# A change to a kernel

A Trainium2 kernel in Tile. Each change is traced through the code before it is run; then its result is given, and at the end why.

## The inputs

From the reference program:

~~~python
D_MODEL = 1024
BATCH = 1
SEQ = 1024
DEPTH = 1
N_META = 16
BLOCK = 128
FRONT = BLOCK
BR_WIDTH = D_MODEL // 2
N_BRANCH = 4
HG_HEADS = 4
HG_DK = BR_WIDTH // HG_HEADS
SB_HEADS = 8
SB_DH = BR_WIDTH // SB_HEADS
POOL_WINDOWS = (2, 4, 8, 16)
POOL_GROUP = BR_WIDTH // len(POOL_WINDOWS)
CONV_WIDTH = 3
D_FF = 4 * D_MODEL
N_SPLIT = 11
IN_COLS = N_SPLIT * BR_WIDTH + N_BRANCH * D_MODEL
EPS = 1e-6
kernel_name = "hybrid_hgrn2_pool_stickbreak_shortconv"
F32 = jnp.float32
_drawn_inputs = setup_inputs
def setup_inputs(seed: int = 0) -> dict:
    key = jax.random.key(seed)
    ks = jax.random.split(key, 16)
    def nrm(k, shape, fan_in):
        return jax.random.normal(k, shape, F32) * (fan_in ** -0.5)
    def gain(k, shape, s=0.02):
        return 1.0 + s * jax.random.normal(k, shape, F32)
    return {
        "x": jax.random.normal(ks[0], (BATCH, SEQ, D_MODEL), F32),
        "meta_tokens": jax.random.normal(ks[1], (N_META, D_MODEL), F32),
        "lb_logits": 0.5 * jax.random.normal(ks[2], (DEPTH, BR_WIDTH), F32),
        "norm1_g": gain(ks[3], (DEPTH, D_MODEL)),
        "w_in": nrm(ks[4], (DEPTH, D_MODEL, IN_COLS), D_MODEL),
        "hg_norm_g": gain(ks[5], (DEPTH, BR_WIDTH)),
        "pool_w": nrm(ks[6], (DEPTH, len(POOL_WINDOWS), POOL_GROUP, POOL_GROUP), POOL_GROUP),
        "pool_scale": gain(ks[7], (DEPTH, BR_WIDTH), 0.1),
        "conv_w": nrm(ks[8], (DEPTH, CONV_WIDTH, BR_WIDTH), CONV_WIDTH),
        "w_branch": nrm(ks[9], (DEPTH, N_BRANCH, BR_WIDTH, D_MODEL), BR_WIDTH),
        "w_o": nrm(ks[10], (DEPTH, D_MODEL, D_MODEL), D_MODEL),
        "norm2_g": gain(ks[11], (DEPTH, D_MODEL)),
        "w_up": nrm(ks[12], (DEPTH, D_MODEL, D_FF), D_MODEL),
        "w_down": nrm(ks[13], (DEPTH, D_FF, D_MODEL), D_FF),
        "final_norm_g": gain(ks[14], (D_MODEL,)),
    }
def setup_inputs(seed=0):
    import zlib
    import numpy as np
    out = dict(_drawn_inputs(seed))
    spreads = {}
    factors = {'meta_tokens': 2.864,
     'norm1_g': 2.753,
     'hg_norm_g': 64.0,
     'norm2_g': 11.296,
     'final_norm_g': 8.246,
     'pool_scale': 4.47}
    for name, (base, spread) in spreads.items():
        noise = np.random.default_rng([zlib.crc32(name.encode()), seed]).standard_normal(out[name].shape)
        drawn = base * np.exp(spread * noise) if base else spread * noise
        out[name] = __import__('jax').numpy.asarray(drawn.astype(out[name].dtype))
    for name, factor in factors.items():
        out[name] = (out[name] * factor).astype(out[name].dtype)
    return out
~~~

## The kernel

This version passes the check below. Parts that the changes do not touch are left out, as marked.

~~~python
from contextlib import ExitStack
import numpy as np
import concourse.bass as bass
import concourse.tile as tile
from concourse import mybir
from concourse.masks import make_identity
from concourse._compat import with_exitstack
F32 = mybir.dt.float32
F32R = mybir.dt.float32r
BF16 = mybir.dt.bfloat16
U8 = mybir.dt.uint8
AF = mybir.ActivationFunctionType
ALU = mybir.AluOpType
P = 128
D = 1024
KD = D // P
T = 1024
NM = 16
L = T + NM
LP = -(-L // 64) * 64
NB = T // P
BW = 512
HEADS = 4
SBH = 8
DFF = 4096
NF = DFF // P
EPS = 1e-6
WINDOWS = (2, 4, 8, 16)
FILL = 1400
QCH = [(0, 512), (512, 512)]
KCH = [(0, 384), (384, 384), (768, 272)]
CCH = [(0, 384), (384, 384), (768, 258)]
FCH = [(0, 256), (256, 256), (512, 256), (768, 272)]
CT_HQ, CT_HF, CT_HI, CT_HG, CT_PV = 0, 4, 8, 12, 16
CT_SQ, CT_SK, CT_SV, CT_CH, CT_CB, CT_CC, CT_G = 20, 24, 28, 32, 36, 40, 44
V_HG, V_PS, V_CW, V_LB = 0, 4, 8, 20
LEVELS = (1, 2, 4, 8, 16, 32, 64)
@with_exitstack
def hybrid_trunk_kernel(ctx: ExitStack, tc: tile.TileContext, x_tok, metas, vecs, gains, w_in, w_br, w_pool,
                        w_o, w_up, w_dn, lvl_mask, out):
    nc = tc.nc
    def pool(name, bufs=1, side=None, stack=ctx):
        return stack.enter_context(tc.tile_pool(name=name, bufs=bufs, side=side, reuse_waits="tile"))
    const = pool("const")
    wst = pool("wst", 2)
    small = pool("small", 4)
    psum = ctx.enter_context(tc.tile_pool(name="psum", bufs=2, space=bass.MemoryType.PSUM))
    PSUM_BUFS = {"mm": 3, "z": 2, "tr": 2, "av": 1}
    dram = ctx.enter_context(tc.tile_pool(name="dram", bufs=1, space=bass.MemoryType.DRAM))
    serial = [0]
    def nm(s):
        serial[0] += 1
        return f"{s}_{serial[0]}"
    def bank(tag):
        return psum.tile([P, 512], F32, tag=tag, name=nm(tag), bufs=PSUM_BUFS[tag])
    def new(pl, shape, dt, tag, bufs=None):
        return pl.tile(shape, dt, tag=tag, name=nm(tag), **({} if bufs is None else {"bufs": bufs}))
    def split(hi, lo, src, eng=None, heng=None):
        if heng:
            heng.tensor_copy(hi, src)
        else:
            nc.scalar.copy(hi, src)
        (eng or nc.vector).tensor_sub(lo, src, hi.bitcast(F32))
# ... lines 64 to 72 left out
    vec = new(const, [P, 24], F32, "vec")
    def load_w(src, kt=KD, pl=wst, sfx="", eng=None, heng=None):
        raw = new(pl, [P, kt, P], F32, "raw" + sfx)
        nc.sync.dma_start(raw, src)
        hi = new(pl, [P, kt, P], F32R, "hi" + sfx)
        lo = new(pl, [P, kt, P], F32R, "lo" + sfx)
        split(hi, lo, raw, eng, heng)
        return hi, lo
    def mm3(ps, lhs, rhs, first, last):
        lh, ll = lhs
        rh, rl = rhs
        nc.tensor.matmul(ps, lh, rh, start=first, stop=False)
        nc.tensor.matmul(ps, lh, rl, start=False, stop=False)
        nc.tensor.matmul(ps, ll, rh, start=False, stop=last)
    def rstd_of(ssq, n, bias=None):
        rows = ssq.shape[0]
        s = new(small, [P, 3], F32, "st")
        m, w, t = (s[:rows, i:i + 1] for i in range(3))
        bias = eps4[:rows] if bias is None else bias
        nc.scalar.activation(t, ssq, AF.Sqrt, scale=4.0 / n, bias=bias)
        nc.vector.tensor_scalar(m, ssq, -4.0 / n, bias, op0=ALU.mult, op1=ALU.subtract)
        nc.vector.reciprocal(w, t)
        nc.vector.scalar_tensor_tensor(t, w, m, w, op0=ALU.mult, op1=ALU.mult)
        nc.vector.scalar_tensor_tensor(w, t, 3.0, w, op0=ALU.add, op1=ALU.mult)
        return w
    def sum_sq(src, junk):
        s = new(small, [P, 1], F32, "ssq", 6)[:src.shape[0]]
        nc.scalar.activation(junk, src, AF.Square, accum_out=s)
        return s
    def turn_T(h, rows, dst_hi, dst_lo, c0):
        for i in range(2):
            ps = bank(("tr", "z")[i]).rearrange("p (k t) -> p k t", k=4)[:, :, :rows]
            for k in range(4):
                nc.tensor.transpose(ps[:, k, :], h[:, (4 * i + k) * P:(4 * i + k + 1) * P], ident[:rows, :rows])
            sl = (slice(None), slice(4 * i, 4 * i + 4), slice(c0, c0 + rows))
            split(dst_hi[sl], dst_lo[sl], ps)
    br_dram = dram.tile([4, 4, P, T], F32, name="br_dram")
    gate_dram = dram.tile([4, KD, P, T], F32, name="gate_dram")
    x1_dram = dram.tile([NB, P, D], F32, name="x1_dram")
    FS = 4
    act_dram = dram.tile([FS, P, T], F32, name="act_dram")
    sum_dram = dram.tile([(NF - FS) // 2, 4, P, 7, P], F32, name="sum_dram")
# ... lines 115 to 120 left out
    def project_chunk(w, c0, n):
        ps = bank("mm")[:, :n]
        for k in range(KD):
            mm3(ps, (w[0][:, k, :], w[1][:, k, :]), (h_hi[:, k, c0:c0 + n], h_lo[:, k, c0:c0 + n]), k == 0,
                k == KD - 1)
        return ps
    def project(ct, chunks):
        w = load_w(w_in[ct])
        for c0, n in chunks:
            yield c0, n, project_chunk(w, c0, n)
    def project_steps(ct, chunks, put):
        w = load_w(w_in[ct])
        for c0, n in chunks:
            ps = bank("mm")[:, :n]
            for k in range(KD):
                mm3(ps, (w[0][:, k, :], w[1][:, k, :]), (h_hi[:, k, c0:c0 + n], h_lo[:, k, c0:c0 + n]), k == 0,
                    k == KD - 1)
                if k < KD - 1:
                    yield 3 * n
            put(c0, n, ps)
            yield 3 * n
# ... lines 142 to 147 left out
        def put_c(c0, n, ps):
            nc.scalar.copy(c[:, c0:c0 + n], ps)
        def put_h(c0, n, ps):
            nc.vector.tensor_mul(c[:, c0:c0 + n], c[:, c0:c0 + n], ps)
        def put_b(c0, n, ps):
            nc.vector.tensor_mul(y[:, c0:c0 + n], y[:, c0:c0 + n], ps)
# ... lines 154 to 160 left out
    def conv_tile(i):
        for _ in conv_steps(i):
            pass
    with ExitStack() as st:
        pl = pool("attn", 1, None, st)
        VW = (NB + 1) * P
# ... lines 167 to 171 left out
        A, B = slice(0, 64), slice(64, 128)
# ... lines 173 to 175 left out
        def clear():
            for i, t in enumerate(kls):
                nc.gpsimd.memset(t[sides[i % 2][1]].bitcast(F32), 0.0)
            for t in vvs:
                nc.gpsimd.memset(t[:, NB, :].bitcast(F32), 0.0)
        def tokens_load(grp):
            tiles = []
            for b in grp:
                rows = P if b < NB else NM
                xt = new(loc, [P, L], F32, "ab"[b % 2])[:, :D]
                nc.sync.dma_start(xt[:rows], x_tok[b] if b < NB else metas)
                tiles.append((b, rows, xt[:rows]))
            return tiles
        def tokens_norm(tiles):
            h = new(pl, [P, NB + 1, 2 * P], F32, "at_h" if tiles[0][0] % 4 else "at_l").rearrange("p a b -> p (a b)")
            hs = [h[:rows, i * D:(i + 1) * D] for i, (_, rows, _) in enumerate(tiles)]
            for (b, rows, x), hh in zip(tiles, hs):
                if b % 2 and b > 1:
                    nc.gpsimd.tensor_mul(hh, x, g1[:rows])
                    nc.scalar.mul(hh, hh, rstd_of(sum_sq(x, junk[:rows]), D))
                else:
                    y = rstd_of(sum_sq(x, hh), D)
                    nc.vector.scalar_tensor_tensor(hh, x, y, g1[:rows], op0=ALU.mult, op1=ALU.mult)
            return [(b, rows, hh) for (b, rows, _), hh in zip(tiles, hs)]
        def tokens_T(normed):
            for b, rows, hh in normed:
                turn_T(hh, rows, h_hi, h_lo, b * P)
        class Pair:
            def __init__(self, pr):
                self.pr = pr
                self.qs, self.kh = ([new(pl, [P, w], F32R, tag, 4) for _ in range(2)]
                                    for w, tag in ((T, "qs"), (LP, "kh")))
                self.kl = kls[pr % 2 * 2:pr % 2 * 2 + 2]
                self.vt = new(loc, [P, L], F32, "a")
            def put_q(self, c0, n, ps):
                cs = slice(c0, c0 + n)
                for q, (own, oth) in zip(self.qs, sides):
                    nc.scalar.copy(q[own, cs], ps[own])
                    nc.vector.tensor_sub(q[oth, cs], ps[own], q[own, cs].bitcast(F32))
            def put_k(self, c0, n, ps):
                cs = slice(c0, c0 + n)
                for kh, kl, (own, oth) in zip(self.kh, self.kl, sides):
                    nc.scalar.copy(kh[own, cs], ps[own])
                    nc.scalar.copy(kh[oth, cs], ps[own])
                    nc.vector.tensor_sub(kl[own, cs], ps[own], kh[own, cs].bitcast(F32))
            def put_v(self, c0, n, ps):
                nc.scalar.copy(self.vt[:, c0:c0 + n], ps)
            def project(self):
                yield from project_steps(CT_SQ + self.pr, QCH, self.put_q)
                yield from project_steps(CT_SK + self.pr, KCH, self.put_k)
                yield from project_steps(CT_SV + self.pr, KCH, self.put_v)
            def values(self):
                self.vv = vvs
                self.br = new(loc, [P, L], F32, "b")[:, :T]
                for b0 in range(0, NB + 1, 4):
                    nb = min(4, NB + 1 - b0)
                    rows = P if b0 < NB else NM
                    ps = bank("tr").rearrange("p (b c) -> p b c", c=P)[:rows, :nb]
                    for b in range(nb):
# ... lines 235 to 241 left out
        class Step:
            def __init__(self, pair, e, j):
                self.pair, self.e, self.j, self.n = pair, e, j, L - j * P
            def scores(self, i):
                n, e, j, pair = self.n, self.e, self.j, self.pair
                cw = n if n <= 512 else -(-n // (64 * -(-n // 512))) * 64
                sg, kp = self.sg, _ = sig[i % 2], keep[i % 2]
                lhs = pair.qs[e][:, j * P:(j + 1) * P]
                for c0 in range(0, n, cw):
                    w = min(cw, n - c0)
                    z = bank("z")[:, :w]
                    ks = slice(j * P + c0, j * P + c0 + w)
                    nc.tensor.matmul(z, lhs, pair.kh[e][:, ks], start=True, stop=False)
                    nc.tensor.matmul(z, lhs, pair.kl[e][:, ks], start=False, stop=True)
                    w1 = min(w, n - 1 - c0)
                    nc.scalar.activation(kp[:, c0 + 1:c0 + 1 + w1], z[:, :w1], AF.Sigmoid, scale=-0.125)
# ... lines 258 to 266 left out
            def turn(self, at):
                j, jj = self.j, self.j % 2
                per = -(-(NB + 1 - j) // -(-(NB + 1 - j) // 4))
                for b0 in range(0, NB + 1 - j, per):
                    nb = min(per, NB + 1 - j - b0)
                    ps = bank("tr").rearrange("p (b c) -> p b c", c=P)[:, :nb]
                    for b in range(nb):
                        nc.tensor.transpose(ps[:, b, :], self.sg[:, (b0 + b) * P:(b0 + b + 1) * P], ident)
                    dst = (slice(None), slice(j + b0, j + b0 + nb), slice(jj * P, (jj + 1) * P))
                    split(at[0][dst], at[1][dst], ps)
                    yield True
            def combine(self, at):
# ... lines 279 to 282 left out
                for i, b in enumerate(order):
                    w = P if b == 2 * g else 2 * P
                    for a in at:
                        nc.tensor.matmul(av[:, :w], pair.vv[e][:, b, :], a[:, b, :w], start=i == 0 and a is at[0],
# ... lines 287 to 298 left out
        pairs = [Pair(0)]
        wk = load_w(w_in[CT_SK], eng=nc.vector, heng=nc.vector)
        wv = load_w(w_in[CT_SV], eng=nc.gpsimd)
        loads += [tokens_load(g) for g in grps[1:2]]
        clear()
# ... lines 304 to 321 left out
        steps, fill, owed, at, fresh = [], iter(()), 0, None, None
        NS = SBH * NB
        def spend(cols):
            while cols > 0:
                c = next(fill, None)
                if c is None:
                    return 0
                cols -= c
            return cols
        for i in range(NS + 2):
            parts, z, r = [], iter(()), i % (2 * NB)
            if i < NS:
                if r == 0:
# ... lines 335 to 337 left out
                    if i + 2 * NB < NS:
                        pairs.append(Pair(pair.pr + 1))
                        fill = pairs[-1].project()
                    else:
                        fill = conv_steps(0)
                z = steps[i].scores(i)
# ... lines 344 to 360 left out
    def pool_values(gi):
        v = new(loc, [P, L], F32, "a")
        for c0, n, ps in project(CT_PV + gi, KCH):
            nc.scalar.copy(v[:, c0:c0 + n], ps)
        return v
    def pool_diff(p2, gi, v):
        win = WINDOWS[gi]
        cur, step, n = v, 1, L
        while step < win:
            n -= step
            nxt = new(loc, [P, L], F32, "b") if step == 1 else cur
            nc.vector.tensor_add(nxt[:, :n], cur[:, :n], cur[:, step:n + step])
            cur, step = nxt, 2 * step
        nc.vector.scalar_tensor_tensor(v[:, :T], cur[:, :T], 1.0 / win, v[:, :T], op0=ALU.mult,
                                       op1=ALU.subtract)
# ... lines 376 to 378 left out
    def pool_map(p2, gi, u):
        pw = load_w(w_pool[gi], 1, p2, "_pl")
        br = new(p2, [P, T], F32, "br")
        for c0, w in QCH:
            cs = slice(c0, c0 + w)
            ps = bank("z")
            mm3(ps, (pw[0][:, 0, :], pw[1][:, 0, :]), (u[0][:, cs], u[1][:, cs]), True, True)
            nc.scalar.activation(br[:, cs], ps, AF.Copy, scale=vec[:, V_PS + gi:V_PS + gi + 1])
        nc.sync.dma_start(br_dram[1, gi], br)
    with ExitStack() as st:
# ... lines 389 to 406 left out
        def column_sums(ps, w, src, eng):
            sh, sl = new(pl, [P, 512], F32R, "sqh", 2), new(pl, [P, 512], F32R, "sql", 2)
            split(sh, sl, src, eng)
            nc.tensor.matmul(ps, w, sh, start=True, stop=False)
            nc.tensor.matmul(ps, w, sl, start=False, stop=True)
# ... lines 412 to 422 left out
        for hd in range(HEADS):
# ... lines 424 to 441 left out
            def to_tokens(dst, src):
                for b0 in range(0, NB + 1, 4):
                    nb = min(4, NB + 1 - b0)
                    rows = P if b0 < NB else NM
                    ps = bank("tr").rearrange("p (b c) -> p b c", c=P)[:rows, :nb]
                    for b in range(nb):
                        c0 = (b0 + b) * P
                        nc.tensor.transpose(ps[:, b, :], src[:, c0:c0 + rows], ident)
                    nc.scalar.copy(dst[:rows, b0:b0 + nb, :], ps)
# ... lines 451 to 461 left out
            for li, h in enumerate(LEVELS):
                ln = L if h <= 8 else T
                def pairs(a, n=ln):
                    return a[:, :n].rearrange("p (b t j) -> p b t j", t=2, j=h)
# ... lines 466 to 469 left out
                if li == 0:
                    nc.gpsimd.tensor_mul(xv[:, :, 1, :], kv[:, :, 1, :], xv[:, :, 0, :])
                    column_sums(ps, unit, xv[:, :, 1, :], nc.vector)
                else:
                    nc.vector.tensor_mul(xv[:, :, 1, :], kv[:, :, 1, :], pairs(g, T)[:, :, 1, :])
                for c in range(NB if li else 0):
                    xc = x[:, c * P:(c + 1) * P]
                    low = xc.rearrange("p (b t j) -> p b t j", t=2, j=h)[:, :, 0, :]
                    if h < 32:
                        nc.tensor.matmul(ps[:, c * 64:(c + 1) * 64], xc, low, start=True, stop=True)
                    else:
                        for r in range(h, P, 2 * h):
                            nc.tensor.matmul(ps[r:r + h, c * h:(c + 1) * h], xc[:, r:r + h], xc[:, r - h:r],
                                             start=True, stop=True)
                dst = sT.rearrange("p c t -> p (c t)").rearrange("p (b t j) -> p b t j", t=2, j=h)[:, :, 0, :]
                if h < 32:
                    nc.vector.copy_predicated(dst, masks[:, li, :].rearrange("p (b j) -> p b j", j=h),
                                              ps.rearrange("p (b j) -> p b j", j=h))
                else:
                    for r in range(h, P, 2 * h):
                        nc.scalar.copy(sT[r:r + h, :, r - h:r], ps[r:r + h, :NB * h].rearrange("p (c j) -> p c j", j=h))
# ... lines 491 to 499 left out
            S = new(pl, [P, NB, P], F32, "S")
# ... lines 501 to 534 left out
    def strassen_prep(pl, hi, lo, th, tl, k):
        t1, t4, t2, t3 = (new(pl, [P, 512], F32, tag, 2) for tag in ("eh", "el", "eh", "el"))
        (h11, l11), (h12, l12), (h21, l21), (h22, l22) = (
            tuple(a[:, kk, c0:c0 + 512].bitcast(F32) for a in (hi, lo))
            for kk, c0 in ((k, 0), (k, 512), (k + 4, 0), (k + 4, 512)))
        def apart(dst, b, a, spare):
            nc.vector.tensor_sub(dst, b[0], a[0])
            nc.vector.tensor_sub(spare, b[1], a[1])
            nc.vector.tensor_add(dst, dst, spare)
        def less(dst, b, t):
            nc.vector.tensor_sub(dst, b[0], t)
            nc.vector.tensor_add(dst, dst, b[1])
        apart(t1, (h12, l12), (h11, l11), t4)
        split(th[0][:, k, :], tl[0][:, k, :], t1)
        less(t2, (h22, l22), t1)
        split(th[1][:, k, :], tl[1][:, k, :], t2)
        apart(t3, (h22, l22), (h12, l12), t4)
        split(th[2][:, k, :], tl[2][:, k, :], t3)
        less(t4, (h21, l21), t2)
        split(th[3][:, k, :], tl[3][:, k, :], t4)
    def reserve(pl, *tags):
        for tag, n, shape in tags:
            for _ in range(n):
                new(pl, [P, shape], F32, tag, n)
    STRASSEN_TAGS = (("go", 3, T), ("cc", 3, 512), ("sf", 2, D), ("sh", 2, D), ("sl", 2, D), ("eh", 2, 512),
                     ("el", 2, 512))
    def t_blocks(pl):
        t = {}
        for w, i in (("h", 0), ("h", 1), ("h", 2), ("l", 0), ("l", 1), ("l", 2), ("h", 3), ("l", 3)):
            t[w, i] = new(pl, [P, 4, 512], F32R, f"t{w}{i}")
        return [t["h", i] for i in range(4)], [t["l", i] for i in range(4)]
    def strassen_load(pl, src_a, src_b):
# ... lines 567 to 582 left out
        eh, el = new(pl, [P, 4, P], F32R, "eh", 2), new(pl, [P, 4, P], F32R, "el", 2)
        split(eh, el, a22)
        return {1: (ah[:, 0:4], al[:, 0:4]), 2: (ah[:, 4:8], al[:, 4:8]), 3: (s34h[:, 1], s34l[:, 1]), 4: (eh, el),
                5: (s12h[:, 0], s12l[:, 0]), 6: (s12h[:, 1], s12l[:, 1]), 7: (s34h[:, 0], s34l[:, 0])}
    def strassen_run(pl, lhs, hi, lo, th, tl, put, ahead, tail=None):
        def blk(k0, c0):
            return hi[:, k0:k0 + 4, c0:c0 + 512], lo[:, k0:k0 + 4, c0:c0 + 512]
        rhs = {1: blk(0, 0), 2: blk(4, 0), 3: blk(4, 512), 4: (th[3], tl[3]), 5: (th[0], tl[0]), 6: (th[1], tl[1]),
               7: (th[2], tl[2])}
        def prod(ps, i, fresh):
            for k in range(4):
                for n, (x, y) in enumerate(((0, 0), (0, 1), (1, 0))):
                    nc.tensor.matmul(ps, lhs[i][x][:, k, :], rhs[i][y][:, k, :], start=fresh and k == 0 and n == 0,
                                     stop=k == 3 and n == 2, skip_group_check=not fresh)
        def keep_copy(ps):
            c = new(pl, [P, 512], F32, "cc", 3)
            nc.scalar.copy(c, ps)
            return c
        al_, be, ga = bank("mm"), bank("z"), bank("tr")
        prod(al_, 1, True)
        c1 = keep_copy(al_)
        prod(be, 5, True)
        c5 = keep_copy(be)
        nxt = ahead()
        prod(al_, 6, False)
        c2 = keep_copy(al_)
        prod(ga, 2, True)
        put(0, 0, ga, c1)
        prod(al_, 7, False)
        put(1, 1, al_, c5)
        if tail is None:
            prod(be, 3, False)
            put(0, 1, be, c2)
            prod(al_, 4, False)
            put(1, 0, al_, None)
        else:
            c7 = keep_copy(al_)
            de = bank("av")
            prod(de, 4, True)
            put(1, 0, de, c7)
            tail()
            prod(be, 3, False)
            put(0, 1, be, c2)
        return nxt
    tstack = ctx.enter_context(ExitStack())
    tpool = pool("tblk", 1, "right", tstack)
    th, tl = t_blocks(tpool)
    with ExitStack() as st:
        p2 = pool("prep", 1, None, st)
        u = None
        for k in range(4):
            strassen_prep(p2, h_hi, h_lo, th, tl, k)
            if k % 2 == 0:
                conv_tile(1 + k // 2)
            v = pool_values(k)
            if k:
                pool_map(p2, k - 1, u)
            u = pool_diff(p2, k, v)
        for i, _ in enumerate(conv_steps(3)):
            if i == 3 * KD:
                pool_map(p2, 3, u)
    lstack.close()
    with ExitStack() as st:
        p2 = pool("gates", 1, None, st)
        reserve(p2, *STRASSEN_TAGS)
        order = (2, 0, 1, 3)
        parts = {}
        def load_branch_w(i, dt):
            raw = new(p2, [P, 4, P], F32, "cc", 3)
            nc.sync.dma_start(raw, w_br[order[i], dt])
            wb = new(p2, [P, 4, P], F32R, "eh", 2), new(p2, [P, 4, P], F32R, "el", 2)
            split(*wb, raw)
            return wb
        def load_branch(i):
            bh, bl = [], []
            for k in range(4):
                if k == 1:
                    parts[i, 0] = load_branch_w(i, 0)
                raw = new(wst, [P, T], F32, "raw") if i == 0 and k < 2 else new(p2, [P, T], F32, "sf", 2)
                nc.sync.dma_start(raw, br_dram[order[i], k])
                bh.append(new(brp, [P, T], F32R, "b_hi", 6))
                bl.append(new(brp, [P, T], F32R, "b_lo", 6))
                split(bh[k], bl[k], raw)
            parts[i] = bh, bl
        def first_branch():
            nonlocal brp
            tstack.close()
            brp = pool("branch", 1, None, st)
            load_branch(0)
        brp = None
        units = [(n, d0) for n in range(4) for d0 in range(0, KD, 2)]
        def gate_load(u):
            if u < len(units):
                ct = CT_G + units[u][0] * KD + units[u][1]
                return strassen_load(p2, w_in[ct], w_in[ct + 1])
        lhs = gate_load(0)
        for u, (n, d0) in enumerate(units):
            outs = [new(p2, [P, T], F32, "go", 3) for _ in range(2)]
            def put(r, c, ps, add):
                dst = outs[r][:, c * 512:(c + 1) * 512]
                if add is None:
                    nc.scalar.activation(dst, ps, AF.Sigmoid)
                else:
                    nc.vector.tensor_add(dst, ps, add)
                    nc.scalar.activation(dst, dst, AF.Sigmoid)
            lhs = strassen_run(p2, lhs, h_hi, h_lo, th, tl, put, lambda: gate_load(u + 1),
                               first_branch if u == len(units) - 1 else None)
            for r in range(2):
                nc.scalar.dma_start(gate_dram[n, d0 + r], outs[r])
        hstack.close()
        wstack = ctx.enter_context(ExitStack())
        wop = pool("wo_w", 8, "right", wstack)
        mixed = new(pool("mixed", 1, "right", wstack), [P, KD, T], F32, "mixed")
        def load_wo(eh, pl, tag):
            wh, wl = [], []
            for k2 in range(KD // 2):
                raw = new(pl, [P, 2, 512], F32, tag, 2)
                nc.sync.dma_start(raw, w_o[eh, k2])
                for i in range(2):
                    wh.append(new(wop, [P, 512], F32R, "wo_h", 8))
                    wl.append(new(wop, [P, 512], F32R, "wo_l", 8))
                    split(wh[-1], wl[-1], raw[:, i, :])
            return wh, wl
        for i, n in enumerate(order):
            if i:
                load_branch(i)
            bh, bl = parts[i]
            for dt in range(KD):
                wb = load_branch_w(i, dt) if dt else parts[i, 0]
                sg = new(p2, [P, T], F32, "go", 3)
                nc.sync.dma_start(sg, gate_dram[n, dt])
                for c0, w in QCH:
                    cs = slice(c0, c0 + w)
                    pb = bank("mm")
                    for k in range(4):
                        mm3(pb, (wb[0][:, k, :], wb[1][:, k, :]), (bh[k][:, cs], bl[k][:, cs]), k == 0, k == 3)
                    if i == 0:
                        nc.vector.tensor_mul(mixed[:, dt, cs], pb, sg[:, cs])
                    else:
                        nc.vector.tensor_mul(sg[:, cs], pb, sg[:, cs])
                        nc.vector.tensor_add(mixed[:, dt, cs], mixed[:, dt, cs], sg[:, cs])
        wo0 = load_wo(0, p2, "sf")
    h2stack = ctx.enter_context(ExitStack())
    h2 = pool("h2", 1, None, h2stack)
    h2_hi = new(h2, [P, KD, T], F32R, "h2_hi")
    h2_lo = new(h2, [P, KD, T], F32R, "h2_lo")
    with ExitStack() as st:
        x1 = new(pool("x1", 1, None, st), [P, NB, D], F32, "x1")
        pl = pool("wo", 1, None, st)
        g2 = new(pl, [P, D], F32, "g2", 1)
        nc.scalar.dma_start(g2, gains[1])
        for eh in range(2):
            es = slice(eh * 512, (eh + 1) * 512)
            wh, wl = wo0 if eh == 0 else load_wo(1, wst, "raw")
            for b in range(NB):
                mh = new(wst, [P, KD, P], F32R, "hi")
                ml = new(wst, [P, KD, P], F32R, "lo")
                split(mh, ml, mixed[:, :, b * P:(b + 1) * P])
                ps = bank("mm")
                for k in range(KD):
                    mm3(ps, (mh[:, k, :], ml[:, k, :]), (wh[k], wl[k]), k == 0, k == KD - 1)
                xr = new(pl, [P, 512], F32, "xr", 3)
                nc.sync.dma_start(xr, x_tok[b, :, es])
                nc.vector.tensor_add(x1[:, b, es], ps, xr)
                if eh == 1:
                    nc.sync.dma_start(x1_dram[b], x1[:, b, :])
                    h = new(pl, [P, D], F32, "h", 2)
                    y = rstd_of(sum_sq(x1[:, b, :], h), D)
                    nc.vector.scalar_tensor_tensor(h, x1[:, b, :], y, g2, op0=ALU.mult, op1=ALU.mult)
                    if b:
                        turn_T(prev, P, h2_hi, h2_lo, (b - 1) * P)
                    prev = h
        turn_T(prev, P, h2_hi, h2_lo, (NB - 1) * P)
    wstack.close()
    t2stack = ctx.enter_context(ExitStack())
    with ExitStack() as st:
        th, tl = t_blocks(pool("tblk2", 1, "right", t2stack))
        dn = rows = early = None
        def load_rows(src, parts):
            raw = new(wst, [P, D], F32, "raw")
            nc.sync.dma_start(raw, src)
            split(*parts, raw)
            return parts
        def down_rows(f, act_parts, wd_parts):
            return load_rows(act_dram[f], act_parts), load_rows(w_dn[f], wd_parts)
        def pair_of(pl, tags, bufs, shape):
            return tuple(new(pl, shape, F32R, tag, bufs) for tag in tags)
        def first_rows():
            nonlocal dn, rows, early
            t2stack.close()
            dn = pool("down_w", 2, "right")
            wide = [new(dn, [P, 2 * D], F32R, "wide") for _ in range(2)]
            rows = [down_rows(f, pair_of(wst, ("hi", "lo"), 2, [P, D]),
                              tuple(w[:, f * D:(f + 1) * D] for w in wide)) for f in range(2)]
            two = new(dn, [P, 2 * D], F32, "s_raw", 1)
            early = [two[:, :D], two[:, D:], new(dn, [P, D], F32, "s_late", 1), new(wst, [P, D], F32, "raw")]
            for t, src in zip(early, (act_dram[2], w_dn[2], act_dram[3], w_dn[3])):
                nc.sync.dma_start(t, src)
        p2 = pool("up", 1, None, st)
        reserve(p2, ("go", 2, T), *STRASSEN_TAGS[1:])
        def up_load(f):
            if f < NF:
                return strassen_load(p2, w_up[f], w_up[f + 1])
        X1A = 4
        def load_x1(blocks):
            for b in blocks:
                nc.sync.dma_start(x1[:, b, :], x1_dram[b])
        for f in range(FS):
            strassen_prep(p2, h2_hi, h2_lo, th, tl, f)
            w = load_w(w_up[f])
            r = new(p2, [P, T], F32, "go", 2)
            for c0, n in QCH:
                cs = slice(c0, c0 + n)
                ps = bank("mm")
                for k in range(KD):
                    mm3(ps, (w[0][:, k, :], w[1][:, k, :]), (h2_hi[:, k, cs], h2_lo[:, k, cs]), k == 0,
                        k == KD - 1)
                nc.scalar.activation(r[:, cs], ps, AF.Relu)
            nc.scalar.activation(r, r, AF.Square)
            nc.sync.dma_start(act_dram[f], r)
        lhs = up_load(FS)
        for f in range(FS, NF, 2):
            outs = [new(p2, [P, T], F32, "go", 2) for _ in range(2)]
            def put(r, c, ps, add):
                dst = outs[r][:, c * 512:(c + 1) * 512]
                if add is None:
                    nc.scalar.activation(dst, ps, AF.Relu)
                else:
                    nc.vector.tensor_add(dst, ps, add)
                    nc.scalar.activation(dst, dst, AF.Relu)
            lhs = strassen_run(p2, lhs, h2_hi, h2_lo, th, tl, put, lambda: up_load(f + 2),
                               first_rows if f + 2 == NF else None)
            for t in outs:
                nc.scalar.activation(t, t, AF.Square)
            (a11, a21), (a12, a22) = ((t[:, :512], t[:, 512:]) for t in outs)
            sums = new(p2, [P, 3, 512], F32, "sums", 1)
            eng = nc.scalar
            if f + 2 == NF:
                eng = nc.sync
                x1 = new(dn, [P, NB, D], F32, "x1", 1)
                load_x1(range(X1A))
            nc.vector.tensor_sub(sums[:, 1], a11, a21)
            nc.vector.tensor_add(a21, a21, a22)
            nc.vector.tensor_sub(sums[:, 0], a21, a11)
            nc.vector.tensor_sub(sums[:, 2], a12, sums[:, 0])
            dst = sum_dram[(f - FS) // 2].rearrange("m p i t -> p i m t")
            for i, t in enumerate((a11, a21, a12, sums[:, 0], sums[:, 2], sums[:, 1], a22)):
                eng.dma_start(dst[:, i], t.rearrange("p (m t) -> p m t", m=4))
        load_x1(range(X1A, NB))
        st.close()
        h2stack.close()
        dw = pool("down", 4)
        def down_std(rows, tags):
            n = len(rows)
            for b in range(NB):
                bs = slice(b * P, (b + 1) * P)
                for eh in range(2):
                    es = slice(eh * 512, (eh + 1) * 512)
                    ps = bank(tags[(2 * b + eh) % len(tags)])
                    for i, (act, wd) in enumerate(rows):
                        mm3(ps, (act[0][:, bs], act[1][:, bs]), (wd[0][:, es], wd[1][:, es]), i == 0, i == n - 1)
                    nc.vector.tensor_add(x1[:, b, es], x1[:, b, es], ps)
        down_std(rows, ("z", "tr", "mm", "z", "tr", "mm", "mm"))
        act2, wd2 = (pair_of(dw, ("wa", "wa"), 4, [P, 7 * 512]) for _ in range(2))
        rows = [tuple(tuple(t[:, i * D:(i + 1) * D] for t in ab) for ab in (act2, wd2)) for i in range(2)]
        for i, t in enumerate(early):
            split(*rows[i // 2][i % 2], t)
        TI = {1: 0, 2: 1, 3: 2, 5: 3, 6: 4, 7: 5, 4: 6}
        SI = {1: 0, 5: 1, 2: 2, 6: 3, 3: 4, 7: 5, 4: 6}
        def down_w(u):
            h, l = pair_of(dw, (("wb", "wb"), ("wa", "wa"))[u // 2 % 2], 4, [P, 7 * 512])
            f = FS + 2 * u
            w1, w2 = new(wst, [P, D], F32, "raw"), new(wst, [P, D], F32, "raw")
            nc.sync.dma_start(w1, w_dn[f])
            nc.sync.dma_start(w2, w_dn[f + 1])
            b11, b12, b21, b22 = w1[:, :512], w1[:, 512:], w2[:, :512], w2[:, 512:]
            ta = new(wst, [P, D], F32, "hi")
            def put(c0, src):
                sl = (slice(None), slice(c0, c0 + src.shape[1]))
                split(h[sl], l[sl], src)
            nc.gpsimd.tensor_sub(ta[:, :512], b12, b11)
            put(0, b11)
            nc.gpsimd.tensor_sub(ta[:, 512:], b22, ta[:, :512])
            nc.gpsimd.tensor_sub(b12, b22, b12)
            put(512, w2)
            put(1536, ta)
            put(2560, b12)
            nc.gpsimd.tensor_sub(b21, b21, ta[:, 512:])
            put(3072, b21)
            return h, l
        def down_s(c, m):
            raw = new(dn, [P, 2 * D], F32, "s_raw", 1)[:, :14 * P].rearrange("p (u j) -> p u j", u=2)
            nc.sync.dma_start(raw, sum_dram[2 * c:2 * c + 2, m].rearrange("u p i t -> p u (i t)"))
            h, l = new(dw, [P, 2, 5 * P], F32R, "s_hi", 2), new(dn, [P, 2 * D], F32R, "wide")
            l = l[:, :10 * P].rearrange("p (u t) -> p u t", u=2)
            split(h, l, raw[:, :, :5 * P])
            late = new(wst, [P, D], F32R, "lo") if (4 * c + m) % 3 else new(dn, [P, D], F32R, "s_late", 1)
            late = late.rearrange("p (v u t) -> p v u t", v=2, u=2)
            split(late[:, 0], late[:, 1], raw[:, :, 5 * P:])
            return (h, l), (late[:, 0], late[:, 1])
        class Unit:
            def __init__(self, tw, c, m):
                self.tw, self.s, self.m = tw, down_s(c, m), m
                self.al, self.be, self.ga = (bank(t) for t in ("mm", "z", "tr"))
            def acc(self, r, c):
                return x1[:, self.m + 4 * r, c * 512:(c + 1) * 512]
            def prod(self, ps, i, fresh=False):
                for k, (th_, tl_) in enumerate(self.tw):
                    rs, ls = slice(TI[i] * 512, (TI[i] + 1) * 512), slice(SI[i] % 5 * P, (SI[i] % 5 + 1) * P)
                    sh, sl = (t[:, k, ls] for t in self.s[SI[i] // 5])
                    for n, (x, y) in enumerate(((sh, th_), (sh, tl_), (sl, th_))):
                        nc.tensor.matmul(ps, x, y[:, rs], start=fresh and k == 0 and n == 0, stop=k == 1 and n == 2,
                                         skip_group_check=not fresh)
            def one(self):
                self.prod(self.al, 1, True)
                nc.vector.tensor_add(self.ga, self.al, self.acc(0, 0))
                self.prod(self.be, 5, True)
                nc.vector.tensor_add(self.acc(1, 1), self.be, self.acc(1, 1))
            def two(self):
                self.prod(self.al, 7)
                nc.vector.tensor_add(self.acc(1, 1), self.al, self.acc(1, 1))
            def three(self):
                self.prod(self.al, 6)
                nc.vector.tensor_add(self.acc(0, 1), self.al, self.acc(0, 1))
                self.prod(self.ga, 2)
                nc.scalar.copy(self.acc(0, 0), self.ga)
                self.prod(self.be, 3)
                nc.vector.tensor_add(self.acc(0, 1), self.be, self.acc(0, 1))
            def four(self):
                self.prod(self.al, 4)
                nc.vector.tensor_add(self.acc(1, 0), self.al, self.acc(1, 0))
            def end(self, prev):
                de = bank("mm")
                prev.two()
                self.prod(self.al, 1, True)
                nc.vector.tensor_add(self.ga, self.al, self.acc(0, 0))
                prev.four()
                self.prod(self.be, 5, True)
                nc.vector.tensor_add(self.acc(1, 1), self.be, self.acc(1, 1))
                self.prod(self.al, 6)
                nc.vector.tensor_add(self.acc(0, 1), self.al, self.acc(0, 1))
                self.prod(de, 4, True)
                nc.vector.tensor_add(self.acc(1, 0), de, self.acc(1, 0))
                final(prev.m + 4, 0)
                self.prod(self.al, 7)
                for c in range(2):
                    nc.vector.tensor_add(self.acc(1, c), self.al, self.acc(1, c))
                self.prod(self.ga, 2)
                nc.scalar.copy(self.acc(0, 0), self.ga)
                final(self.m + 4, 1)
                self.prod(self.be, 3)
                nc.vector.tensor_add(self.acc(0, 1), self.be, self.acc(0, 1))
                final(self.m, 1)
        NU = (NF - FS) // 2
        down_std(rows, ("z", "tr"))
        fg, outs = None, None
        def final(b, eh):
            es, fs = slice(eh * 512, (eh + 1) * 512), slice((1 - eh) * 512, (2 - eh) * 512)
            o = outs.pop()
            bias = new(small, [P, 1], F32, "bias")
            nc.vector.tensor_scalar(bias, sum_sq(x1[:, b, fs], o[:, fs]), 4.0 / D, 4.0 * EPS, op0=ALU.mult, op1=ALU.add)
            nc.gpsimd.tensor_mul(x1[:, b, fs], x1[:, b, fs], fg[:, fs])
            y = rstd_of(sum_sq(x1[:, b, es], o[:, es]), D, bias)
            nc.scalar.mul(o[:, fs], x1[:, b, fs], y)
            nc.scalar.dma_start(out[b, :, fs], o[:, fs])
            nc.vector.scalar_tensor_tensor(o[:, es], x1[:, b, es], y, fg[:, es], op0=ALU.mult, op1=ALU.mult)
            nc.sync.dma_start(out[b, :, es], o[:, es])
        prev, last = None, NU // 2 - 1
        for c in range(NU // 2):
            tw = [down_w(2 * c), down_w(2 * c + 1)]
            if c == last:
                fg = new(wst, [P, D], F32, "hi")
                nc.sync.dma_start(fg, gains[2])
                wide = [new(dw, [P, 7 * 512], F32, ("wa", "wb")[c % 2]) for _ in range(3)]
                outs = [t[:, i * D:(i + 1) * D] for t in wide for i in range(3)]
            for m in range(4):
                unit = Unit(tw, c, m)
                if c == last and m == 3:
                    unit.end(prev)
                    break
                unit.one()
                if prev:
                    prev.two()
                unit.three()
                if c == last:
                    final(m, 1)
                if prev:
                    prev.four()
                    if c == last and m:
                        final(prev.m + 4, 0)
                prev = unit
def _level_masks():
    m = np.zeros((P, 576), np.float32)
    s = np.arange(P)[:, None]
    for li, h in enumerate(LEVELS):
        t0 = np.arange(64) // h * 2 * h
        m[:, li * 64:(li + 1) * 64] = (s >= t0 + h) & (s < t0 + 2 * h)
    m[:, 448:] = np.eye(P)
    return m
def _layout(i):
    i = {k: np.asarray(v) for k, v in i.items()}
    def rows(w):
        r, c = w.shape
        return np.ascontiguousarray(w.reshape(r // P, P, c // P, P).transpose(2, 1, 0, 3))
    def cols(v):
        return v.reshape(-1, P).T
    vecs = np.concatenate([cols(i["hg_norm_g"][0]), cols(i["pool_scale"][0]),
                           i["conv_w"][0].reshape(3, 4, P).transpose(2, 1, 0).reshape(P, 12),
                           cols(i["lb_logits"][0])], axis=1)
    gains = np.stack([np.broadcast_to(g, (P, D)) for g in (i["norm1_g"][0], i["norm2_g"][0], i["final_norm_g"])])
    return {
        "x_tok": i["x"][0, ::-1].reshape(NB, P, D),
        "metas": i["meta_tokens"][::-1],
        "vecs": vecs,
        "gains": gains,
        "w_in": rows(i["w_in"][0]),
        "w_br": np.stack([rows(w) for w in i["w_branch"][0]]),
        "w_pool": i["pool_w"][0].reshape(4, P, 1, P),
        "w_o": i["w_o"][0].reshape(KD // 2, 2, P, 2, 512).transpose(3, 0, 2, 1, 4),
        "w_up": rows(i["w_up"][0]),
        "w_dn": i["w_down"][0].reshape(NF, P, D),
        "lvl_mask": _level_masks(),
    }
def kernel(**inputs):
# ... lines 1007 to 1012 left out
    for name, a in _layout(inputs).items():
        a = np.ascontiguousarray(a)
        arrays[f"in_{name}_dram"] = a
        args.append(nc.dram_tensor(f"in_{name}_dram", a.shape, _mybir.dt.from_np(a.dtype), kind="ExternalInput").ap())
    args.append(nc.dram_tensor("out_0_dram", (NB, P, D), F32, kind="ExternalOutput").ap())
# ... lines 1018 to 1023 left out
~~~

## The check

Each version is built for the chip and then run in the instruction-level simulator with its race detector on. The run must end, and the outputs must be finite and agree with the reference within bounds. A version can fail by a data race, a semaphore race, a deadlock, NaN or inf, wrong values, a read of memory that it has not written, or a refusal by the build. The simulator fills memory that was never written with NaN and refuses most reads of bytes that still belong to an earlier tile. Tile gives a tile its slot at its first write; tiles of one tag take their slots in the order in which the code first writes them, while other ready work may be reordered; a deadlock over slots is found when the kernel is built. The race detector takes semaphore waits and drains, with what follows from them, as order. Queue order serves between TensorE's matmuls and transposes, except in the row-tile case below; on another engine it does not order a compute instruction's write after an earlier compute instruction's read, whatever the distance. It also counts as data races, when nothing orders them, two engines on one PSUM bank and 32-partition quadrant, reads included; two matmuls from different row tiles of one tiling mode into one bank and quadrant; and two Pool instructions in which different Q7 cores both read or both write the same 16 partitions, the cores being counted from each operand's start partition. A wait on an engine's compute instruction covers its earlier compute instructions. Most reads of SBUF or PSUM bytes last written under another tensor's name are refused, padding included.

## Change 1, to the kernel above

~~~diff
--- before.py
+++ after.py
@@ -787,9 +787,11 @@
         def load_x1(blocks):
             for b in blocks:
                 nc.sync.dma_start(x1[:, b, :], x1_dram[b])
+        w = load_w(w_up[0])
         for f in range(FS):
+            nxt = load_w(w_up[f + 1]) if f + 1 < FS else None
             strassen_prep(p2, h2_hi, h2_lo, th, tl, f)
-            w = load_w(w_up[f])
+            nxt = nxt or up_load(FS)
             r = new(p2, [P, T], F32, "go", 2)
             for c0, n in QCH:
                 cs = slice(c0, c0 + n)
@@ -800,7 +802,8 @@
                 nc.scalar.activation(r[:, cs], ps, AF.Relu)
             nc.scalar.activation(r, r, AF.Square)
             nc.sync.dma_start(act_dram[f], r)
-        lhs = up_load(FS)
+            w = nxt
+        lhs = w
         for f in range(FS, NF, 2):
             outs = [new(p2, [P, T], F32, "go", 2) for _ in range(2)]
             def put(r, c, ps, add):
~~~

### Trace

1. The diff by hunk.
   - Hunk 1 adds `w = load_w(w_up[0])` ahead of the loop. At the top of each trip it adds `nxt = load_w(w_up[f + 1]) if f + 1 < FS else None`, which uses pool `wst`, tags `raw`, `hi`, `lo`, two slots each.
   - Hunk 1 also replaces `w = load_w(w_up[f])` after `strassen_prep` with `nxt = nxt or up_load(FS)`. Its tiles come from `strassen_load(p2, ...)`.
   - Hunk 2 adds `w = nxt` at the end of the trip, and `lhs = w` replaces `lhs = up_load(FS)`.

2. Does each trip multiply by the right weights?
   - FS = 4. Before the loop, w is w_up[0].
   - f=0: nxt is w_up[1], the projection reads w_up[0], then w becomes w_up[1].
   - f=1 reads w_up[1] and f=2 reads w_up[2], having loaded w_up[3].
   - f=3: `f + 1 < FS` is 4 < 4, so nxt is None, and the projection reads w_up[3].
   - The stores to `act_dram[f]` keep their indices, so each row block holds its own f.

3. Does `nxt or up_load(FS)` ever test a tensor or call twice? `load_w` ends in `return hi, lo`, a non-empty tuple, so it is true by its length and `up_load` is not called for f=0, 1, 2. At f=3, `up_load(4)` runs once, since 4 < NF = 32, and returns the dictionary keyed 1 to 7. `w = nxt` then binds the dictionary after the last `w[0][:, k, :]`, and `lhs = w` hands it to `strassen_run`. This matches the former type and value.

4. Slots of `hi` and `lo` in `wst`.
   - w_up[0] takes one slot and w_up[1] the other.
   - At f=1, the w_up[2] tile is first written after the readers of w_up[0], the trip-0 matmuls, are finished. Those need only w_up[0], h2 and `mm` banks drained by Relu, so no cycle arises.
   - At f=2, w_up[3] waits likewise for trip 1.
   - The most tiles held at once is two, equal to the pool's `bufs`. `raw` is given back after its own `split`.

5. What did the slots hold before? `mh`, `ml` and the `load_wo(1, wst, "raw")` tiles use the same three tags. Their readers are matmuls and splits of the earlier block, which do not depend on any weight of this stage. The `hi` tile is wholly written by `heng`/scalar copy and `lo` by `tensor_sub`, so the matmuls read no stale byte under an older name.

6. Moving `up_load(FS)` before the f=3 projection: can it take a slot that w_up[3] still needs?
   - `strassen_load` is partly left out; its printed end takes `eh` and `el` in p2. Any `wst` use is not visible.
   - Were it to take one `hi` slot, the tile freed by trip 2 serves. Were it to take more, its write would be held until the f=3 matmuls release w_up[3]. Those matmuls need nothing of `nxt`, and w_up[3] was first written earlier in code.
   - On the printed lines there is no circular wait.

7. `eh` and `el`, two slots of 512 each. `strassen_prep` at f=3 writes t1 and t2 in `eh`, t4 and t3 in `el`, all read inside that call. The load is still called after that prep, so the tag order prep(3), then load(4) is unchanged. The trip body between the old and new positions makes only an `mm` bank and `go`. In the printed lines, `go` sees r(0) to r(3) and then `outs` in the same order as before.

8. Names and closures: could rebinding `w` or `nxt` disturb another function? `first_rows` uses `w` only inside a generator with its own scope, `nxt` in `strassen_run` is local there, and the lambda captures `f`. Nothing later in this block reads `w` beyond `lhs = w`.

9. New operands and space. `load_w` keeps the same source shapes w_up[0..3], and no tag, size or pool is added, so space does not grow. The matmul operands are the same F32R tiles. The loads go through `nc.sync.dma_start`; the Trainium skill says that the completion semaphore is what orders a DMA with a later user, and Tile derives that wait from the tile access. No semaphore line is hand-written.

10. PSUM: the `mm` banks and the `start`/`stop` flags of each projection are as before, with k == 0 opening each group in its own bank. No bank is held longer.

11. Weighing: the riskiest new access is the write of the first Strassen operands while w_up[3] is live. It closes on the f=3 projection not depending on `nxt` and on two `wst` slots covering w and nxt. The hidden body of `strassen_load` leaves a small doubt about slots. The forecast is that the version passes.

Verdict before the run: it passes the check (chance of passing: 90 in 100).

### Result

The version passed the check. It also gave the right result on a Trainium2 chip.

## Why change 1 passed

A near version deadlocked:

~~~text
DeadlockException: Deadlock detected!
Tile el_1821_11937 (needed by I-11947, InstTensorTensor from kernel.py::541) is waiting for a slot of tag 'el' of pool 'up' (bufs=2); all of that tag's slots are held by el_1817_11931, el_1819_11935.
Tile eh_1820_11936 (needed by I-11943, InstTensorTensor from kernel.py::545) is waiting for a slot of tag 'eh' of pool 'up' (bufs=2); all of that tag's slots are held by eh_1816_11930, eh_1818_11934.
Tile sh_1838_12056 (needed by I-12058, InstTensorCopy from kernel.py::62) is waiting for a slot of tag 'sh' of pool 'up' (bufs=2); all of that tag's slots are held by sh_1812_11920, sh_1814_11926.
[cut]
~~~

From that version to this one:

~~~diff
--- before.py
+++ after.py
@@ -790,6 +790,7 @@
         w = load_w(w_up[0])
         for f in range(FS):
-            nxt = load_w(w_up[f + 1]) if f + 1 < FS else up_load(FS)
+            nxt = load_w(w_up[f + 1]) if f + 1 < FS else None
             strassen_prep(p2, h2_hi, h2_lo, th, tl, f)
+            nxt = nxt or up_load(FS)
             r = new(p2, [P, T], F32, "go", 2)
             for c0, n in QCH:
~~~

The dangerous place is where the first Strassen load sits relative to `strassen_prep` at f=3. Both use tags `eh` and `el` of pool `up`, two slots each. The prep needs both slots of each tag: `less(t2, (h22, l22), t1)` writes t2 in `eh` while reading t1, and t3 in `el` is written while t4, the spare, is still to be used.

The load's `eh, el` are product 4's left operand in `strassen_run`. Its right operand is `th[3], tl[3]`, whose k=3 part only prep(3) writes. If the load takes its slots first, prep waits for product 4 and product 4 waits for prep.

The near version called `up_load(FS)` before the prep. By name order, `eh_1816` and `el_1817` are the load's, `eh_1818` and `el_1819` are t1 and t4, and the waiting `eh_1820` and `el_1821` are t2 and t3. The `sh_1838` wait is likely a later load stuck behind the same cycle.

Here `nxt = nxt or up_load(FS)` stands after the prep. Prep's tiles free through prep's own splits and subtractions, and the load's `eh` and `el` then wait for those. The rule that first writes of one tag follow code order comes from the check. The message shows which tiles wait and which hold the slots; that the load's tiles are held until product 4 is read from `strassen_run`.

The trace in hindsight. The forecast was right. Step 7 decided it: "the tag order prep(3), then load(4) is unchanged". It did not say what the order protects, namely that the load's `eh` and `el` live until product 4, which needs prep(3)'s `th[3]`.

Step 11 places the main risk on w_up[3] and "two `wst` slots"; the near version's message names `eh`, `el` and `sh` of pool `up`. That is a misplaced emphasis, while the closing line on `wst` is itself sound.

Step 6 rested on the left-out body of `strassen_load`; the clean build settles its slot doubt.

To carry over. When a load is hoisted ahead of a helper that shares its two-slot tags, check whether the load's tiles live until work that needs the helper's results. If they do, and the helper needs every slot, the load's first writes must come after the helper's in code order.
